# A change to a kernel

A Trainium2 kernel in Tile. Each change is traced through the code before it is run; then its result is given, and at the end why.

## The inputs

From the reference program:

~~~python
D_MODEL = 1024
BATCH = 1
SEQ = 512
DEPTH = 2
GRID_W = 64
CTX_LEN = 256
RWKV_WIDTH = D_MODEL // 2
HEAD_DIM = 64
RWKV_HEADS = RWKV_WIDTH // HEAD_DIM
LORA_W = 64
LORA_A = 64
LORA_G = 128
DECAY_SCALE = 0.606531
GN_EPS = 6.4e-4
RWKV_COLS = 3 * RWKV_WIDTH + 2 * LORA_W + 2 * LORA_A + LORA_G
RWKV_SPLITS = (RWKV_WIDTH, 2 * RWKV_WIDTH, 3 * RWKV_WIDTH, 3 * RWKV_WIDTH + LORA_W, 3 * RWKV_WIDTH + 2 * LORA_W,
               3 * RWKV_WIDTH + 2 * LORA_W + LORA_A, 3 * RWKV_WIDTH + 2 * LORA_W + 2 * LORA_A)
HYENA_WIDTH = D_MODEL // 2
HYENA_COLS = 3 * HYENA_WIDTH
FILTER_BANDS = 16
FILTER_EMB = 1 + 2 * FILTER_BANDS
FILTER_HIDDEN = 64
HYENA_MIN_DECAY = math.log(1e-2) / 1.5
HYENA_MAX_DECAY = math.log(1e-2) / 0.3
GATE_COLS = 2 * D_MODEL
PROJ_COLS = RWKV_COLS + HYENA_COLS + GATE_COLS
N_EXPERTS = 16
N_GROUPS = 4
EXPERTS_PER_GROUP = N_EXPERTS // N_GROUPS
TOP_K = 2
D_EXPERT = D_MODEL
MOE_BLOCK = 128
ALPHA = (2 * DEPTH) ** 0.25
LN_EPS = 1e-5
~~~

The reference program's inputs, by name, type and shape:

~~~text
x: float32 [1, 512, 1024]
c: float32 [1, 1024]
ctx: float32 [1, 256, 1024]
c_ctx: float32 [1024]
w_mod: float32 [2, 1024, 6144]
b_mod: float32 [2, 6144]
w_in: float32 [2, 1024, 5504]
rwkv_mu: float32 [2, 1920]
rwkv_w0: float32 [2, 2, 512]
rwkv_w2: float32 [2, 2, 64, 512]
rwkv_a0: float32 [2, 2, 512]
rwkv_a2: float32 [2, 2, 64, 512]
rwkv_g2: float32 [2, 128, 512]
rwkv_k_k: float32 [2, 512]
rwkv_k_a: float32 [2, 512]
rwkv_r_k: float32 [2, 512]
rwkv_lnx_g: float32 [2, 512]
rwkv_lnx_b: float32 [2, 512]
hy_conv_w: float32 [2, 3, 1536]
hy_conv_b: float32 [2, 1536]
hy_f_w1: float32 [2, 33, 64]
hy_f_b1: float32 [2, 64]
hy_f_w2: float32 [2, 64, 64]
hy_f_b2: float32 [2, 64]
hy_f_w3: float32 [2, 64, 64]
hy_f_b3: float32 [2, 64]
hy_f_wout: float32 [2, 64, 512]
hy_freq: float32 [2, 64]
hy_bias: float32 [2, 512]
w_branch: float32 [2, 2, 512, 1024]
w_out: float32 [2, 1024, 1024]
ln_g: float32 [2, 2, 1024]
ln_b: float32 [2, 2, 1024]
w_router: float32 [1024, 16]
router_bias: float32 [16]
w_gate: float32 [2, 16, 1024, 1024]
w_up: float32 [2, 16, 1024, 1024]
w_down: float32 [2, 16, 1024, 1024]
~~~

## The kernel

This version passes the check below. Parts that the changes do not touch are left out, as marked.

~~~python
import math
from contextlib import ExitStack
import numpy as np
import concourse.bass as bass
from concourse import mybir
F32 = mybir.dt.float32
F32R = mybir.dt.float32r
I32 = mybir.dt.int32
AF = mybir.ActivationFunctionType
ALU = mybir.AluOpType
AX = mybir.AxisListType
PSUM = bass.MemoryType.PSUM
# ... lines 13 to 48 left out
def dft_tables(n, N):
# ... lines 50 to 62 left out
    inv = np.concatenate([re, im], 0)
    fwd = fwd.reshape(n // 128, 128, N).transpose(1, 0, 2)
    inv = inv.reshape(N // 128, 128, n).transpose(1, 0, 2)
    return fwd.astype(np.float32), inv.astype(np.float32)
def shape_constants():
    C = {}
# ... lines 69 to 75 left out
    C["ident"] = np.eye(128, dtype=np.float32)
# ... lines 77 to 87 left out
    for n in (NLAT, NCTX):
# ... lines 89 to 92 left out
        ze.append(np.concatenate([tt[:, None], np.cos(ang), -np.sin(ang)], -1).astype(np.float32).T)
        dist = np.abs(pos - n // 2) * np.float32(2.0 / n)
        deltas = np.abs(np.linspace(math.log(1e-2) / 1.5, math.log(1e-2) / 0.3, 512, dtype=np.float32))
        de.append(np.exp(-dist[:, None] * deltas[None, :]).astype(np.float32).reshape(n // 128, 128, 512))
# ... lines 97 to 100 left out
    r = np.zeros((128, 512), np.float32)
# ... lines 102 to 108 left out
    caps = np.zeros((128, 2, 3, 16), np.float32)
# ... lines 110 to 114 left out
    C["caps"] = caps.reshape(128, -1)
    C["tokid"] = (np.arange(128)[:, None] + 128 * np.arange(6)[None, :]).astype(np.float32)
    return {k: np.ascontiguousarray(v, dtype=np.float32) for k, v in C.items()}
class Rwkv:
    def __init__(self, tc, nc, C, pools, emit_ctx=True):
# ... lines 120 to 128 stand in the diff
        self.PT, self.TT = {}, {}
        for d in range(2):
            for i in range(self.RING):
                t = pool.tile([128, 8, 65], F32, name=f"P{d}{i}", tag=f"P{d}{i}")
# ... lines 133 to 149 stand in the diff
        rkk = w.tile([128, 3, 4, 128], F32, name="rkk", tag="rkk")
        nc.sync.dma_start(rkk, C['rkk'][pr])
        rT, kT, kkT = rkk[:, 0], rkk[:, 1], rkk[:, 2]
# ... lines 153 to 164 stand in the diff
            nc.vector.tensor_tensor_scan(cf, C['scan'], tf, 0.0, ALU.mult, ALU.add)
        else:
            nc.vector.tensor_tensor_scan(cf[:, ::-1], C['scan'], tf[:, ::-1], 0.0, ALU.mult, ALU.add)
        P = self.PT[d, i % self.RING]
        o = 1 if d == 0 else 0
        nc.scalar.activation(P[:, :, o:o+64], cum, AF.Exp, scale=-DS/2)
        iP = w.tile([128, 4, 128], F32, name="iP", tag="iP")
        nc.scalar.activation(iP.rearrange("p a (c t) -> p (a c) t", t=64), cum, AF.Exp, scale=DS/2)
        g = w.tile([128, 4, 128], F32, name="g", tag="g")
        for j in range(4):
            nc.scalar.activation(g[:, j, :], ta[:, j, :], AF.Identity, bias=C['ka0'][:, j:j+1], scale=C['ka1'][:, j:j+1])
        an = ta
        nc.gpsimd.tensor_scalar(an, ta, -0.5, -0.5, ALU.mult, ALU.add)
# ... lines 178 to 184 stand in the diff
            return ap if d == 0 else ap[:, :, :, ::-1]
        TT = self.TT[d, i % self.RING]
        T = [TT[:, c] for c in range(2)]
        Pv = P.rearrange("p (j c) t -> p c j t", c=2)
        cjt = lambda ap: ap.rearrange("p j (c t) -> p c j t", t=64)
        rev = slice(None) if d == 0 else slice(None, None, -1)
        po = 0 if d == 0 else 1
        for h in range(2):
            hs = slice(64*h, 64*h+64)
            if emit:
# ... lines 195 to 218 stand in the diff
                pE4 = pE.rearrange("p j (b t) -> p j b t", t=64); pO4 = pO.rearrange("p j (b t) -> p j b t", t=64)
                Ud = U[:, d, c]
                T4 = T[c].rearrange("p j h (b t) -> p j h b t", t=64)
                nc.scalar.copy(Ud[0:64, js, 0:64], pE[0:64, :, 0:64])
                nc.scalar.copy(T[c][64:128, js, 0, 0:64], pE[64:128, :, 0:64])
                nc.scalar.copy(Ud[64:128, js, 64:128], pO[64:128, :, 128:192])
                nc.scalar.copy(T[c][0:64, js, 1, 128:192], pO[0:64, :, 128:192])
                if emit:
                    me = M[:, 1:3].rearrange("p b t -> p (b t)")[:, None, :]; mo = M[:, 0:2].rearrange("p b t -> p (b t)")[:, None, :]
                    nc.vector.tensor_tensor(Ud[0:64, js, 64:192], pE[0:64, :, 64:192], me[0:64].to_broadcast([64, 2, 128]), ALU.mult)
                    nc.vector.tensor_tensor(T[c][64:128, js, 0, 64:192], pE[64:128, :, 64:192], me[64:128].to_broadcast([64, 2, 128]), ALU.mult)
                    nc.vector.tensor_tensor(T[c][0:64, js, 1, 0:128], pO[0:64, :, 0:128], mo[0:64].to_broadcast([64, 2, 128]), ALU.mult)
                    m1 = M[:, None, 1, :]; m0 = M[:, None, 0, :]
                    nc.vector.tensor_tensor(Ud[64:128, js, 0:64], pO[64:128, :, 64:128], m1[64:128].to_broadcast([64, 2, 64]), ALU.mult)
                    nc.vector.tensor_tensor(Ud[64:128, js, 128:192], pO[64:128, :, 0:64], m0[64:128].to_broadcast([64, 2, 64]), ALU.mult)
                else:
                    m0 = M[:, None, 0, :]
                    lo, hi = slice(0, 64), slice(64, 128)
# ... lines 237 to 244 stand in the diff
        ip = pl['inv']
        Uh = U.rearrange("p d c j x -> p (d c j) x")
        tt, stt = nc.vector.tensor_tensor, nc.vector.scalar_tensor_tensor
        cols = C['cols']
# ... lines 249 to 252 left out
        for i in range(2):
            S = ip.tile([128, 16, 32], F32, name="S", tag="S", bufs=2)
            src = fv(flat(Uh), 128 + 32 * i, [(1, 16), (192, 16), (16, 2)])
            nc.vector.transpose(S.rearrange("p t (h a) -> p t h a", a=2), src)
# ... lines 257 to 273 left out
        for b, n in ((4, 2), (8, 1)):
            st, bb = 34 * b, b * b
            for second in range(2):
                for q in range(n):
                    o = q * st
# ... lines 279 to 283 left out
                if second:
                    for q in range(n):
                        nc.vector.tensor_reduce(fv(Xf, q * st + 16 * b, [(16, b), (1, b)]), fv(tmp, q * bb * b, [(bb, b), (b, b), (1, b)]), AX.X, ALU.add)
# ... lines 287 to 295 left out
        W = self.W
        psm = pl['psi']
        half = lambda h: slice(64 * h, 64 * h + 64)
        pw = [psm.tile([128, 16, 16], F32, name="pw", tag=f"psi{h}") for h in range(2)]
        for e in range(2):
            for hc in range(16):
                for h in range(2):
                    q = slice(64 * h + 32 * e, 64 * h + 32 * e + 32)
                    nc.tensor.matmul(pw[h][q, hc], Uh[q, hc, 128 + 32 * e:160 + 32 * e], ZT[q, hc, 0:16], start=True, stop=True)
        for h in range(2):
            nc.scalar.copy(W[half(h), :, 0:16], pw[h][half(h)])
        pz = [psm.tile([128, 16, 16], F32, name="pz", tag=f"psi{h}") for h in range(2)]
        for e in range(2):
            for hc in range(16):
                for h in range(2):
                    q = slice(64 * h + 32 * e, 64 * h + 32 * e + 32)
                    nc.tensor.matmul(pz[h][q, hc], W[q, hc], Z[q, hc, 16:32], start=True, stop=True)
# ... lines 313 to 317 left out
        pw = [psm.tile([128, 16, 32], F32, name="pw", tag=f"psi{h}") for h in range(2)]
        for hc in range(16):
            for h in range(2):
                lo, hi = slice(64 * h, 64 * h + 32), slice(64 * h + 32, 64 * h + 64)
                nc.tensor.matmul(pw[h][hi, hc], Uh[lo, hc, 160:192], ZT[lo, hc], start=True, stop=True)
        for h in range(2):
            lo, hi = slice(64 * h, 64 * h + 32), slice(64 * h + 32, 64 * h + 64)
            nc.scalar.copy(WT[hi], pw[h][hi])
            nc.vector.tensor_copy(Uh[lo, :, 128:160], Z[lo])
            nc.vector.tensor_copy(Uh[hi, :, 160:192], Z[hi])
        pz = [psm.tile([128, 16, 32], F32, name="pz", tag=f"psi{h}") for h in range(2)]
        for hc in range(16):
            for h in range(2):
                lo, hi = slice(64 * h, 64 * h + 32), slice(64 * h + 32, 64 * h + 64)
                nc.tensor.matmul(pz[h][lo, hc], WT[hi, hc], Z[hi, hc], start=True, stop=True)
        for h in range(2):
            lo = slice(64 * h, 64 * h + 32)
            nc.scalar.copy(Uh[lo, :, 160:192], pz[h][lo])
# ... lines 336 to 343 stand in the diff
        nc.sync.dma_start(R[64:128, :, 0, :], V[64:128])
        nc.sync.dma_start(R[0:64, :, 1, :], V[0:64])
    def start(self):
        nc = self.nc
        self.R = {}
        for d, ch in ((0, 0), (1, 3)):
            R = self.pools['R'].tile([128, 4, 2, 64], F32, name=f"R{d}", tag=f"R{d}")
            nc.vector.memset(R[0:64, :, 0, :], 0.0)
            nc.vector.memset(R[64:128, :, 1, :], 0.0)
            self.load_V(d, ch, R)
            self.R[d] = R
# ... lines 355 to 357 left out
    def chain(self, B, step, n):
        nc, C, pl = self.nc, self.C, self.pools
        for d in range(2):
            pos = 2*n + step
            seq = self.order(d)
            chunk = seq[pos]
            c = chunk % 2
# ... lines 365 to 427 stand in the diff
    def __init__(self, tc, A, dbg=None):
        self.tc, self.nc, self.A = tc, tc.nc, A
        self.dbg = dbg or {}
        self.stop = self.dbg.get("stop")
    def hilo(self, hi, lo, src):
        self.nc.scalar.copy(hi, src)
        self.nc.vector.tensor_tensor(lo, src, f32(hi), ALU.subtract)
    def mm3(self, out, lh, ll, rh, rl, first, last):
        mm = self.nc.tensor.matmul
        mm(out, lh, rh, start=first, stop=False)
        mm(out, lh, rl, start=False, stop=False)
        mm(out, ll, rh, start=False, stop=last)
# ... lines 440 to 442 left out
    def run(self):
        with ExitStack() as st:
            self.g = st.enter_context(self.tc.tile_pool(name="glob", bufs=1))
            self.dr = st.enter_context(self.tc.tile_pool(name="dr", bufs=1, space=DRAM))
# ... lines 447 to 455 left out
    def setup(self):
        nc, A = self.nc, self.A
        self.C = C = {}
        for k in ("ident", "maskR", "scan", "cols", "i16", "bones", "sel4", "caps"):
# ... lines 460 to 463 left out
        for l in range(2):
# ... lines 465 to 473 left out
            self.par.append(p)
            self.dpar.append(d)
# ... lines 476 to 493 left out
    def layer(self, l):
# ... lines 495 to 498 left out
        with ExitStack() as st:
            self.mix_st = st.enter_context(ExitStack())
            self.mix = self.mix_st.enter_context(tc.tile_pool(name="mix", bufs=1, side="right"))
            with ExitStack() as s2:
                self.project(l, s2)
            if self.stop == ("B", l):
# ... lines 505 to 509 left out
            with ExitStack() as s2:
                self.merge(l, s2, st)
# ... lines 512 to 515 left out
    def mod(self, l):
        nc, C, A = self.nc, self.C, self.A
        with ExitStack() as st:
            wr = st.enter_context(self.tc.tile_pool(name="mraw", bufs=3))
            wh = st.enter_context(self.tc.tile_pool(name="mhl", bufs=3))
            sm = st.enter_context(self.tc.tile_pool(name="msm", bufs=2))
            ps = st.enter_context(self.tc.tile_pool(name="mps", bufs=2, space=PSUM))
            pt = st.enter_context(self.tc.tile_pool(name="mpt", bufs=1, space=PSUM))
# ... lines 524 to 529 left out
            for n in range(12):
                raw = wr.tile([128, 8, 512], F32, name="raw", tag="raw")
                (nc.sync if n % 2 == 0 else nc.scalar).dma_start(raw, A["w_mod"][l, n])
                acc = ps.tile([4, 512], F32, name="acc", tag="acc")
                for k2 in range(4):
                    hi = wh.tile([128, 2, 512], F32R, name="hi", tag="hi")
                    lo = wh.tile([128, 2, 512], F32R, name="lo", tag="lo")
                    self.hilo(hi, lo, raw[:, 2 * k2:2 * k2 + 2])
                    for i in range(2):
                        k = 2 * k2 + i
                        nc.tensor.matmul(acc, self.c4[:, k, :], hi[:, i], start=(k == 0), stop=False)
                        nc.tensor.matmul(acc[0:2], self.c4[:, k, 0:2], lo[:, i], start=False, stop=(k == 7))
                row = sm.tile([4, 512], F32, name="row", tag="row")
                nc.scalar.copy(row, acc)
# ... lines 544 to 547 left out
            nc.vector.tensor_tensor(m, pm, bm[:, :, None].to_broadcast([128, 48, 2]), ALU.add)
            for b in (8, 32):
                nc.vector.tensor_scalar(m[:, b:b + 8], m[:, b:b + 8], 1.0, None, ALU.add)
            pr = ps.tile([96, 128], F32, name="pr", tag="acc")
            mm_ = sm.tile([128, 2, 48], F32, name="mm_", tag="mm_")
            nc.vector.tensor_copy(mm_, m.rearrange("p b s -> p s b"))
            nc.tensor.transpose(pr, mm_.rearrange("p s b -> p (s b)"), C["ident"])
            rs = sm.tile([96, 128], F32, name="rs", tag="rs")
            nc.vector.tensor_copy(rs, pr)
            nc.sync.dma_start(self.modrow[l].rearrange("s b c -> (s b) c"), rs)
        self.dump(f"d_mod{l}", self.modT[l])
    def project(self, l, st):
        nc, C, A, tc = self.nc, self.C, self.A, self.tc
        par, dpar, m = self.par[l], self.dpar[l], self.modT[l]
        pool = lambda name, bufs, **kw: st.enter_context(tc.tile_pool(name=name, bufs=bufs, **kw))
        xp, xin, wr, wh, sg = pool("xT", 1), pool("xin", 2), pool("braw", 4), pool("bhl", 2), pool("bst", 2)
        ps = pool("bps", 2, space=PSUM)
# ... lines 565 to 574 stand in the diff
            xb = {}
            for tb in tbs:
                xb[tb] = xin.tile([128, 1024], F32, name="xb", tag="xb", bufs=4)
                nc.sync.dma_start(xb[tb], self.xsrc(l, tb))
            n = 128 * len(tbs)
            c0 = 128 * tbs[0]
            for k in range(8):
                p = ps.tile([128, 512], F32, name="pl", tag="pl")
                for i, tb in enumerate(tbs):
                    nc.tensor.transpose(p[:, 128 * i:128 * i + 128], xb[tb][:, 128 * k:128 * k + 128], C["ident"])
# ... lines 585 to 587 left out
        def block(b, ctx):
            raw = wr.tile([128, 8, 128], F32, name="raw", tag="raw")
            (nc.sync if b % 2 == 0 else nc.scalar).dma_start(raw, A["w_in"][l, b])
            hi = wh.tile([128, 8, 128], F32R, name="hi", tag="hi")
            lo = wh.tile([128, 8, 128], F32R, name="lo", tag="lo")
            self.hilo(hi, lo, raw)
            pl = ps.tile([128, 512], F32, name="pl", tag="pl")
            px = ps.tile([128, 256], F32, name="px", tag="px") if ctx else None
            L, X = slice(256, 768), slice(0, 256)
            for k in range(8):
                f, e = k == 0, k == 7
                mm = nc.tensor.matmul
                mm(pl, hi[:, k], xh[:, k, L], start=f, stop=False)
                mm(pl, hi[:, k], xl[:, k, L], start=False, stop=False)
                if ctx:
                    mm(px, hi[:, k], xh[:, k, X], start=f, stop=False)
                    mm(px, hi[:, k], xl[:, k, X], start=False, stop=False)
                mm(pl, lo[:, k], xh[:, k, L], start=False, stop=e)
                if ctx:
                    mm(px, lo[:, k], xh[:, k, X], start=False, stop=e)
            return pl, px
        stt = nc.vector.scalar_tensor_tensor
        def shift(b, pl, px, dst):
            om, mu = dpar[:, b:b + 1], par[:, P_MU + b:P_MU + b + 1]
            nc.scalar.activation(dst[:, 256:768], pl, AF.Identity, scale=om)
            if px is not None:
                nc.scalar.activation(dst[:, 0:256], px, AF.Identity, scale=om)
# ... lines 615 to 617 left out
            for p0, p1 in zip(cuts, cuts[1:]):
                P = slice(p0, p1)
                qd = (a + p0) // 480
                v, d = pl[P], dst[P, 256:768]
# ... lines 622 to 626 left out
                stt(d, v, mu[P], d, ALU.mult, ALU.add)
                if px is not None:
                    v, d = px[P], dst[P, 0:256]
                    v, d = (v[:, 0:255], d[:, 1:256]) if a + p0 < 960 else (v[:, 1:256], d[:, 0:255])
                    stt(d, v, mu[P], d, ALU.mult, ALU.add)
        def conv(h, pl, px, dst):
            cw = lambda i: par[:, P_CW + 12 * i + h:P_CW + 12 * i + h + 1]
            cb = par[:, P_CB + h:P_CB + h + 1]
            for p, a, n in ((pl, 256, 512), (px, 0, 256)):
                if p is None:
                    continue
                nc.scalar.activation(dst[:, a:a + n], p, AF.Identity, scale=cw(1), bias=cb)
                stt(dst[:, a + 1:a + n], p[:, 0:n - 1], cw(0), dst[:, a + 1:a + n], ALU.mult, ALU.add)
                stt(dst[:, a:a + n - 1], p[:, 1:n], cw(2), dst[:, a:a + n - 1], ALU.mult, ALU.add)
        on = self.ctx_on
        T = slice(0 if on else 256, 768)
# ... lines 643 to 645 left out
        for b, dst, fn in ((12, self.lw, AF.Tanh), (13, self.la, None), (14, self.lg, AF.Sigmoid)):
            cx = on or b < 14
            shift(b, *block(b, cx), dst)
            if fn is not None:
                S = slice(0 if cx else 256, 768)
                nc.scalar.activation(dst[:, S], dst[:, S], fn)
        for j in range(4):
# ... lines 653 to 656 left out
            kk, t = st_tile("kk"), st_tile("t0")
            nc.scalar.activation(kk, k, AF.Square, scale=par[:, P_KK + j:P_KK + j + 1])
            for a, n in full:
                p = ps.tile([128, 512], F32, name="pq", tag="pq")
# ... lines 661 to 666 left out
            for i, src in ((0, r), (1, k), (2, kk)):
                q0 = p0 if i == 0 else 0
                nc.sync.dma_start(self.rkk[q0:6, :, i, j, :].rearrange("q p t -> p q t"),
                                  src[:, 128 * q0:768].rearrange("p (q t) -> p q t", t=128))
            tf, tb = st_tile("tf"), st_tile("tb")
# ... lines 672 to 679 stand in the diff
            nc.vector.tensor_tensor(tb[:, T], r[:, T], k[:, T], ALU.mult)
            nc.vector.tensor_tensor(tb[:, T], tb[:, T], tf[:, T], ALU.mult)
            rb = sg.tile([128, 128], F32, name="rb", tag="rb")
            nc.vector.tensor_scalar(rb, C["bones"], par[:, P_RK + j:P_RK + j + 1], None, ALU.mult)
            for a, n in segs:
                p = ps.tile([128, 512], F32, name="pq", tag="pq")
                nc.tensor.matmul(p[:, :n], rb, tb[:, a:a + n], start=True, stop=True)
                nc.vector.tensor_tensor(tf[:, a:a + n], p[:, :n], v[:, a:a + n], ALU.mult)
            a = T.start
            nc.sync.dma_start(self.bvd[2 * j:2 * j + 2, :, a:768].rearrange("h c t -> (h c) t"), tf[:, a:768])
            for rev, dd in ((False, self.Vd), (True, self.Vr)):
                vt = st_tile("vt")
                if rev:
                    vr = st_tile("vr")
                    nc.scalar.copy(vr, v[:, ::-1])
                for a, n in full:
                    p = ps.tile([128, 512], F32, name="pq", tag="pq")
                    for i in range(n // 128):
                        src = (vr if rev else v)[:, a + 128 * i:a + 128 * i + 128]
                        nc.tensor.transpose(p[:, 128 * i:128 * i + 128], src, C["ident"])
                    nc.scalar.copy(vt[:, a:a + n], p[:, :n])
                v4 = vt.rearrange("p (b h c) -> p b h c", h=2, c=64)
                for c2 in range(2):
                    for h in range(2):
                        dst = dd[1 - c2 if rev else c2::2, 64 * (1 - h):64 * (1 - h) + 64, j, :].rearrange("b t c -> t b c")
                        src = v4[64 * c2:64 * c2 + 64, :, h, :]
                        if rev:
                            src = src[:, ::-1]
                        nc.sync.dma_start(dst, src)
        for j in range(4):
# ... lines 710 to 713 left out
            nc.vector.tensor_tensor(z[:, T], uv[:, T], u1[:, T], ALU.mult)
            nc.sync.dma_start(self.zd[j][:, T], z[:, T])
            conv(j, *block(15 + j, on), u0)
            nc.sync.dma_start(self.x0d[j][:, T], u0[:, T])
        for j in range(16):
            gs = st_tile("t0")
            pl, px = block(27 + j, on)
            nc.scalar.activation(gs[:, 256:768], pl, AF.Sigmoid)
            if on:
                nc.scalar.activation(gs[:, 0:256], px, AF.Sigmoid)
            nc.sync.dma_start(self.gd[j][:, T], gs[:, T])
        for nm, src in (("lw", self.lw), ("la", self.la), ("lg", self.lg)):
            self.dump(f"d_{nm}{l}", src)
        for nm, src in (("rkk", self.rkk), ("Vd", self.Vd), ("bvd", self.bvd), ("zd", self.zd), ("x0d", self.x0d), ("gd", self.gd)):
            self.dump(f"d_{nm}{l}", src)
    def xsrc(self, l, tb):
        if l == 0:
            return self.A["ctx"][128 * tb:128 * tb + 128] if tb < 2 else self.A["x"][128 * (tb - 2):128 * (tb - 2) + 128]
        return self.xd[tb]
# ... lines 733 to 740 stand in the diff
                 ka0=dp[:, 31:35], ka1=dp[:, 35:39], Y=self.Y, ident=C["ident"], maskR=C["maskR4"], scan=C["scan"], cols=C["cols"], i16=C["i16"])
        Rwkv(tc, nc, c, pools, emit_ctx=self.ctx_on).run()
        if f"d_Y{l}" in self.A:
            a = 0 if self.ctx_on else 4
            nc.sync.dma_start(self.A[f"d_Y{l}"][:, a:], self.Y[:, a:])
    def merge(self, l, st, outer):
        nc, C, A, tc = self.nc, self.C, self.A, self.tc
# ... lines 748 to 753 left out
        with ExitStack() as s2:
# ... lines 755 to 768 left out
            mg = st.enter_context(tc.tile_pool(name="mg", bufs=1, side="right"))
            mh = mg.tile([128, 8, NTOK], F32R, name="mh", tag="mh")
            ml = mg.tile([128, 8, NTOK], F32R, name="ml", tag="ml")
            wr, wh, sg = pool(s2, "draw", 2), pool(s2, "dhl", 2), pool(s2, "dst", 2)
            ps = pool(s2, "dps", 2, space=PSUM)
            for db in range(8):
                w = wr.tile([128, 2, 4, 128], F32, name="wb", tag="wb")
                nc.sync.dma_start(w, A["w_branch"][l, db])
                hi = wh.tile([128, 2, 4, 128], F32R, name="hi", tag="hi")
                lo = wh.tile([128, 2, 4, 128], F32R, name="lo", tag="lo")
                self.hilo(hi, lo, w)
# ... lines 780 to 783 left out
                for a, n in segs:
                    p = [ps.tile([128, 512], F32, name=f"pb{i}", tag=f"pb{i}") for i in range(2)]
                    for i in range(2):
                        for k in range(4):
                            self.mm3(p[i][:, :n], hi[:, i, k], lo[:, i, k], yh[i][:, k, a:a + n], yl[i][:, k, a:a + n], k == 0, k == 3)
                    S = slice(a, a + n)
# ... lines 790 to 793 left out
        wr, wh, sg, rp = pool(st, "oraw", 2), pool(st, "ohl", 3), pool(st, "ost", 2), pool(st, "orow", 1)
        ps, po = pool(st, "ops", 1, space=PSUM), pool(st, "opo", 6, space=PSUM)
# ... lines 796 to 801 left out
        nc.scalar.dma_start(lng, A["ln_g"][l, 0][None, :].to_broadcast([128, 1024]))
        nc.scalar.dma_start(lnb, A["ln_b"][l, 0][None, :].to_broadcast([128, 1024]))
# ... lines 804 to 809 left out
        for h in range(2):
            H = slice(512 * h, 512 * h + 512)
            p = {tb: po.tile([128, 512], F32, name="po", tag="po") for tb in tbs}
            for q in range(4):
# ... lines 814 to 818 left out
                for tb in tbs:
                    K = slice(128 * tb, 128 * tb + 128)
# ... lines 821 to 827 left out
        for tb in tbs:
# ... lines 829 to 836 left out
            for q in range(2):
                p = ps.tile([128, 4, 128], F32, name="ph", tag="ph")
                for i in range(4):
                    k = 4 * q + i
                    nc.tensor.transpose(p[:, i], h_[:, 128 * k:128 * k + 128], C["ident"])
# ... lines 842 to 867 left out
    def rwkv_out(self, l, st, yh, yl):
        nc, C, tc = self.nc, self.C, self.tc
        par = self.par[l]
        on = self.ctx_on
        sg = st.enter_context(tc.tile_pool(name="fst", bufs=2))
        s1 = st.enter_context(tc.tile_pool(name="fs1", bufs=1))
        ps = st.enter_context(tc.tile_pool(name="fps", bufs=2, space=PSUM))
# ... lines 875 to 878 left out
        Y = self.Y[:, c0:].rearrange("p c j x -> p (c j) x")
# ... lines 880 to 897 left out
                    nc.tensor.transpose(p[:, i], self.Y[:, 4 * cg + i, 2 * jp:2 * jp + 2], C["ident"])
# ... lines 899 to 915 left out
    def hyena(self, l, st, yh, yl):
        nc, C, A, tc = self.nc, self.C, self.A, self.tc
# ... lines 918 to 921 left out
        ps, pz = pool("hps", 2, space=PSUM), pool("hpz", 1, space=PSUM)
# ... lines 923 to 988 left out
                    nc.tensor.transpose(p[:, 128 * j:128 * j + 128], zt[:, j, 128 * b:128 * b + 128], C["ident"])
# ... lines 990 to 1045 left out
    def moe(self, l, st):
        nc, C, A, tc = self.nc, self.C, self.A, self.tc
# ... lines 1048 to 1058 left out
        R = lambda shape, name, dt=F32: rt.tile(shape, dt, name=name, tag=name)
# ... lines 1060 to 1065 left out
        with ExitStack() as s2:
            tp = pool(s2, "rtmp", 1)
            ps = pool(s2, "rps", 1, space=PSUM)
            Q = lambda shape, name: tp.tile(shape, F32, name=name, tag=name)
# ... lines 1070 to 1093 left out
            G = 4 * nb
            hi, lo = Q([128, G, 2], "hi"), Q([128, G, 2], "lo")
# ... lines 1096 to 1196 left out
            od = Q([128, 16], "od")
# ... lines 1198 to 1209 left out
            bk, rw = Q([128, 2, nb], "bk"), Q([128, 2, nb], "rw")
# ... lines 1211 to 1235 left out
        with ExitStack() as s2:
            P = dict(wh=pool(s2, "ehl", 4), x=pool(s2, "ex", 2), a=pool(s2, "ea", 2), pg=pool(s2, "epg", 2, space=PSUM), wr=wr)
# ... lines 1238 to 1249 left out
        with ExitStack() as s2:
# ... lines 1251 to 1258 left out
            for tb in range(b0, 6):
                y = []
                for i in range(2):
                    y.append(sg.tile([128, 1024], F32, name=f"y{i}", tag=f"y{i}"))
# ... lines 1263 to 1273 left out
    def expert(self, l, P, ev, idx, out):
        nc, C, A = self.nc, self.C, self.A
        n = len(idx)
        xh, xl, ah, al = [], [], [], []
        for u in range(n):
            xg = P["x"].tile([128, 1024], F32, name="xg", tag="xg")
            nc.gpsimd.indirect_dma_start(out=xg, out_offset=None, in_=self.hd, in_offset=bass.IndirectOffsetOnAxis(ap=idx[u], axis=0))
            xh.append(P["x"].tile([128, 8, 128], F32R, name="xh", tag="xh", bufs=3))
            xl.append(P["x"].tile([128, 8, 128], F32R, name="xl", tag="xl", bufs=3))
# ... lines 1283 to 1286 left out
                    nc.tensor.transpose(p[:, i], xg[:, 128 * k:128 * k + 128], C["ident"])
                self.hilo(xh[u][:, 4 * q:4 * q + 4], xl[u][:, 4 * q:4 * q + 4], p)
            ah.append(P["a"].tile([128, 8, 128], F32R, name="ah", tag="ah"))
            al.append(P["a"].tile([128, 8, 128], F32R, name="al", tag="al"))
        def chunk(c, lh, ll, tag):
# ... lines 1292 to 1294 left out
            for s in range(4):
                hi = P["wh"].tile([128, 2, 512], F32R, name="hi", tag="hi")
                lo = P["wh"].tile([128, 2, 512], F32R, name="lo", tag="lo")
# ... lines 1298 to 1312 left out
                    nc.tensor.transpose(p[:, i], a[:, 128 * i:128 * i + 128], C["ident"])
# ... lines 1314 to 1360 left out
    arrays, A = {}, {}
    for k, v in {**layout(inputs), **shape_constants()}.items():
        arrays["in_" + k] = v
        A[k] = nc.dram_tensor("in_" + k, v.shape, mybir.dt.from_np(v.dtype), kind="ExternalInput").ap()
# ... lines 1365 to 1369 left out
~~~

## The check

Each version is built for the chip and then run in the instruction-level simulator with its race detector on. The run must end, and the outputs must be finite and agree with the reference within bounds. A version can fail by a data race, a semaphore race, a deadlock, NaN or inf, wrong values, a read of memory that it has not written, or a refusal by the build. The simulator fills memory that was never written with NaN and refuses most reads of bytes that still belong to an earlier tile. Tile gives a tile its slot at its first write; tiles of one tag take their slots in the order in which the code first writes them, while other ready work may be reordered; a deadlock over slots is found when the kernel is built.

## Change 1, to the kernel above

~~~diff
--- before.py
+++ after.py
@@ -120,9 +120,10 @@
         self.tc, self.nc, self.C = tc, nc, C
         self.pools = pools
         self.emit_ctx = emit_ctx
-    RING = 3
-    AHEAD = 2
-    CD = 1
+    RING = 2
+    AHEAD = 1
+    CD = 0
+    NK2 = 2
     def setup(self):
         nc, C = self.nc, self.C
         pool = self.pools['st']
@@ -133,17 +134,30 @@
                 nc.vector.memset(t[:, :, 0 if d == 0 else 64], 1.0)
                 self.PT[d, i] = t
                 t = pool.tile([128, 2, 4, 2, 192], F32, name=f"T{d}{i}", tag=f"T{d}{i}")
+                nc.vector.memset(t.rearrange("p c j h x -> p (c j h x)"), 0.0)
                 for c in range(2):
                     nc.gpsimd.tensor_copy(t[0:64, c, :, 0, 0:64], C['ident'][0:64, None, 0:64].to_broadcast([64, 4, 64]))
                     nc.gpsimd.tensor_copy(t[64:128, c, :, 1, 128:192], C['ident'][64:128, None, 64:128].to_broadcast([64, 4, 64]))
                 self.TT[d, i] = t
         self.W = pool.tile([128, 16, 32], F32, name="W", tag="W")
         nc.vector.memset(self.W, 0.0)
-    def jit(self, B, d, i):
+        self.Us = [pool.tile([128, 2, 2, 4, 192], F32, name=f"U{i}", tag=f"U{i}") for i in range(self.RING)]
+        for t in self.Us if not self.emit_ctx else ():
+            nc.gpsimd.memset(t.rearrange("p d c j x -> p (d c j x)"), 0.0)
+        self.K2, self.nk2 = [], 0
+        for i in range(self.NK2):
+            t = pool.tile([128, 2, 4, 2, 2, 64], F32, name=f"K2{i}", tag=f"K2{i}")
+            nc.vector.memset(t.rearrange("p c j h q x -> p (c j h q x)"), 0.0)
+            self.K2.append(t)
+        self.PB, self.SB = [], []
+        for d in range(2):
+            for l, n in ((self.PB, "PB"), (self.SB, "SB")):
+                t = pool.tile([128, 4, 128], F32, name=f"{n}{d}", tag=f"{n}{d}")
+                nc.vector.memset(t, 0.0)
+                l.append(t)
+    def front(self, B, d, i):
+        nc, C, pl = self.nc, self.C, self.pools
         pr = B['pr'][d]
-        self._jit(B, d, pr, i)
-    def _jit(self, B, d, pr, i):
-        nc, C, pl = self.nc, self.C, self.pools
         t0 = 128 * pr
         emit = self.emit_ctx or pr >= 2
         w = pl['w']
@@ -153,12 +167,12 @@
         tw = w.tile([128, 4, 128], F32, name="tw", tag="tw")
         ta = w.tile([128, 4, 128], F32, name="ta", tag="ta")
         for (dst, wt, src, b) in ((tw, C['w2'], C['lw'], C['w0h']), (ta, C['a2'], C['la'], C['a0h'])):
-            ps = pl['psm'].tile([128, 4, 128], F32, name="psl", tag="psm")
+            ps = pl['psl'].tile([128, 4, 128], F32, name="psl", tag="psl")
             for j in range(4):
-                nc.tensor.matmul(ps[:, j, :], wt[64*d:64*d+64, 128*j:128*j+128], src[64*d:64*d+64, t0:t0+128], start=True, stop=True)
+                nc.tensor.matmul(ps[:, j, :], wt[:, d, 128*j:128*j+128], src[:, t0:t0+128], start=True, stop=True)
             for j in range(4):
                 nc.scalar.activation(dst[:, j, :], ps[:, j, :], AF.Tanh, bias=b[:, 4*d+j:4*d+j+1], scale=0.5)
-        nc.gpsimd.tensor_scalar(tw, tw, 1.0, None, ALU.add)
+        nc.gpsimd.tensor_scalar(tw, tw, 1.0, 1.0, ALU.mult, ALU.add)
         cum = tw.rearrange("p j (c t) -> p (j c) t", t=64)
         cf = tf = tw.rearrange("p a b -> p (a b)")
         if d == 0:
@@ -178,7 +192,8 @@
         kkiP = w.tile([128, 4, 128], F32, name="kkiP", tag="kkiP")
         nc.gpsimd.tensor_tensor(kkiP, kkT, iP, ALU.mult)
         nc.gpsimd.tensor_tensor(iP, kT, iP, ALU.mult)
-        K2 = pl['k2'].tile([128, 2, 4, 3, 64], F32, name="K2", tag="K2")
+        K2 = self.K2[self.nk2 % len(self.K2)]
+        self.nk2 += 1
         def jct(ap):
             return ap.rearrange("p j (c t) -> p j c t", t=64)
         def od(ap):
@@ -195,24 +210,30 @@
                 nc.vector.tensor_tensor(TT[hs, :, :, h, 64:128], cjt(rT[hs]), Pv[hs, :, :, o:o+64], ALU.mult)
             ko = 128 if h == 0 else 0
             nc.gpsimd.tensor_tensor(TT[hs, :, :, h, ko:ko+64][:, :, :, rev], cjt(kkT[hs]), Pv[hs, :, :, po:po+64], ALU.mult)
-        nc.vector.tensor_tensor(od(K2[:, :, :, 1, :].rearrange("p c j t -> p j c t")), jct(iP), jct(g), ALU.mult)
-        nc.vector.tensor_tensor(od(K2[0:64, :, :, 0, :].rearrange("p c j t -> p j c t")), jct(kkiP)[0:64], jct(an)[0:64], ALU.mult)
-        nc.vector.tensor_tensor(od(K2[64:128, :, :, 2, :].rearrange("p c j t -> p j c t")), jct(kkiP)[64:128], jct(an)[64:128], ALU.mult)
-        U = B['U']
+        lo, hi = slice(0, 64), slice(64, 128)
+        for h, hs, s0, s1 in ((0, lo, 0, 1), (1, hi, 1, 0)):
+            dst = lambda q: od(K2[hs, :, :, h, q, :].rearrange("p c j t -> p j c t"))
+            nc.vector.tensor_tensor(dst(s1), jct(iP)[hs], jct(g)[hs], ALU.mult)
+            nc.vector.tensor_tensor(dst(s0), jct(kkiP)[hs], jct(an)[hs], ALU.mult)
+        B['T'][d], B['P'][d], B['K2'][d] = T, P, K2
+    def back(self, B, d, i):
+        nc, C, pl = self.nc, self.C, self.pools
+        emit = self.emit_ctx or B['pr'][d] >= 2
+        U, T, K2 = B['U'], B['T'][d], B['K2'][d]
         for c in range(2):
             for jp in range(2):
                 pE = pl['psm'].tile([128, 2, 256], F32, name="pE", tag="psm")
                 pO = pl['psm'].tile([128, 2, 256], F32, name="pO", tag="psm")
                 for jj in range(2):
                     j = 2*jp + jj
-                    lE = K2[0:64, c, j, 0:2, :]; lO = K2[64:128, c, j, 1:3, :]
+                    lE = K2[:, c, j, 0]; lO = K2[:, c, j, 1]
                     if emit:
-                        nc.tensor.matmul(pE[:, jj, 0:192], lE, T[c][0:64, j, 0, :], start=True, stop=True)
-                        nc.tensor.matmul(pO[:, jj, 0:192], lO, T[c][64:128, j, 1, :], start=True, stop=True)
+                        nc.tensor.matmul(pE[:, jj, 0:192], lE, T[c][:, j, 0, :], start=True, stop=True)
+                        nc.tensor.matmul(pO[:, jj, 0:192], lO, T[c][:, j, 1, :], start=True, stop=True)
                     else:
                         v3 = lambda ap: ap.rearrange("p (b t) -> p b t", t=64)[:, ::2, :]
-                        nc.tensor.matmul(v3(pE[:, jj, 0:192]), lE, v3(T[c][0:64, j, 0, :]), start=True, stop=True)
-                        nc.tensor.matmul(v3(pO[:, jj, 0:192]), lO, v3(T[c][64:128, j, 1, :]), start=True, stop=True)
+                        nc.tensor.matmul(v3(pE[:, jj, 0:192]), lE, v3(T[c][:, j, 0, :]), start=True, stop=True)
+                        nc.tensor.matmul(v3(pO[:, jj, 0:192]), lO, v3(T[c][:, j, 1, :]), start=True, stop=True)
                 js = slice(2*jp, 2*jp+2)
                 M = C['maskR'][:, d]
                 b4 = lambda ap: ap.rearrange("p j (b t) -> p j b t", t=64)
@@ -237,8 +258,6 @@
                     for (dst, src, ps_) in ((Ud[0:64, js, 128:192], pE[0:64, :, 128:192], lo), (T[c][64:128, js, 0, 128:192], pE[64:128, :, 128:192], hi),
                                             (T[c][0:64, js, 1, 0:64], pO[0:64, :, 0:64], lo), (Ud[64:128, js, 128:192], pO[64:128, :, 0:64], hi)):
                         nc.vector.tensor_tensor(dst, src, m0[ps_].to_broadcast([64, 2, 64]), ALU.mult)
-        B['T'][d] = T
-        B['P'][d] = P
     def inverse(self, B):
         nc, C, pl = self.nc, self.C, self.pools
         U = B['U']
@@ -336,8 +355,8 @@
     def new(self, n):
         fp = n
         bp = (1 - n) if n < 2 else 5 - (n - 2)
-        U = self.pools['U'].tile([128, 2, 2, 4, 192], F32, name="U", tag="U")
-        return dict(U=U, T={}, P={}, pr=(fp, bp))
+        U = self.Us[n % self.RING]
+        return dict(U=U, T={}, P={}, K2={}, pr=(fp, bp))
     def load_V(self, d, chunk, R):
         nc, C = self.nc, self.C
         V = C['Vr' if d else 'Vd'][chunk]
@@ -365,63 +384,67 @@
             emit = self.emit_ctx or chunk >= 4
             R = self.R[d]; T = B['T'][d][c]; U = B['U'][:, d, c]; P = B['P'][d]
             x = d if self.CD else 0
-            pE = pl['psC'].tile([128, 2, 4, 64], F32, name=f"cE{d}", tag=f"cE{x}")
-            pO = pl['psC'].tile([128, 2, 4, 64], F32, name=f"cO{d}", tag=f"cO{x}")
+            lo, hi = slice(0, 64), slice(64, 128)
+            mm = nc.tensor.matmul
+            pA = pl['psC'].tile([128, 4, 128], F32, name="pA", tag=f"cA{x}")
+            pB = pl['psC'].tile([128, 4, 128], F32, name="pB", tag=f"cB{x}")
             for j in range(4):
-                nc.tensor.matmul(pE[64:128, 0, j], T[:, j, 0, 128:192], R[:, j, 0], start=True, stop=True)
-                nc.tensor.matmul(pO[0:64, 0, j], T[:, j, 1, 0:64], R[:, j, 1], start=True, stop=True)
-            Psb = pl['c'].tile([128, 4, 64], F32, name=f"Ps{d}", tag=f"Ps{d}")
-            nc.scalar.copy(Psb[0:64], pE[64:128, 0])
-            nc.vector.tensor_copy(Psb[64:128], pO[0:64, 0])
+                mm(pA[lo, j, lo], T[:, j, 0, 128:192], R[:, j, 0], start=True, stop=True)
+                mm(pA[hi, j, hi], T[:, j, 1, 0:64], R[:, j, 1], start=True, stop=True)
+            PB, SB = self.PB[d], self.SB[d]
+            nc.scalar.copy(PB[lo, :, lo], pA[lo, :, lo])
+            nc.vector.tensor_copy(PB[hi, :, hi], pA[hi, :, hi])
             last = pos == 11
+            if emit:
+                ts_ = ((slice(0, 128), slice(0, 128)), (slice(64, 192), slice(0, 128)))
+            else:
+                ts_ = ((slice(0, 64), lo), (slice(128, 192), hi))
             for j in range(4):
-                nc.tensor.matmul(pE[0:64, 0, j], U[0:64, j, 128:192], Psb[0:64, j], start=True, stop=True)
-                nc.tensor.matmul(pO[64:128, 0, j], U[64:128, j, 128:192], Psb[64:128, j], start=True, stop=True)
-            SA = pl['c'].tile([128, 4, 64], F32, name=f"SA{d}", tag=f"SA{d}")
-            nc.scalar.copy(SA[0:64], pE[0:64, 0])
-            nc.vector.tensor_copy(SA[64:128], pO[64:128, 0])
-            if emit:
-                eT, oT, eo, oo, eU, oU = slice(0, 128), slice(64, 192), slice(0, 128), slice(0, 128), slice(0, 128), slice(0, 128)
-            else:
-                eT, oT, eo, oo, eU, oU = slice(0, 64), slice(128, 192), slice(0, 64), slice(64, 128), slice(0, 64), slice(64, 128)
+                for h in range(2):
+                    mm(pB[ts_[h][1], j, 64*h:64*h+64], T[:, j, h, ts_[h][0]], R[:, j, h], start=(j + h == 0), stop=False, skip_group_check=True)
             for j in range(4):
-                nc.tensor.matmul(pE[eo, 1, j], T[:, j, 0, eT], R[:, j, 0], start=(j == 0), stop=False, skip_group_check=True)
-                nc.tensor.matmul(pO[oo, 1, j], T[:, j, 1, oT], R[:, j, 1], start=(j == 0), stop=False, skip_group_check=True)
+                mm(pA[lo, j], U[:, j, 128:192], PB[:, j], start=True, stop=True)
+            nc.scalar.copy(SB[lo, :, lo], pA[lo, :, lo])
+            nc.vector.tensor_copy(SB[hi, :, hi], pA[lo, :, hi])
             for j in range(4):
-                nc.tensor.matmul(pE[eo, 1, j], U[0:64, j, eU], SA[0:64, j], start=False, stop=(j == 3), skip_group_check=True)
-                nc.tensor.matmul(pO[oo, 1, j], U[64:128, j, oU], SA[64:128, j], start=False, stop=(j == 3), skip_group_check=True)
+                mm(pB[:, j], U[:, j, 0:128], SB[:, j], start=False, stop=(j == 3), skip_group_check=True)
+            pE, pO = pB[:, :, lo], pB[:, :, hi]
             if not last:
                 Rn = pl['R'].tile([128, 4, 2, 64], F32, name=f"R{d}", tag=f"R{d}")
                 self.load_V(d, seq[pos+1], Rn)
                 li = 64 if d == 0 else 0
                 Pv = P.rearrange("p (j c) t -> p j c t", c=2)[:, :, c, li:li+1]
-                nc.vector.tensor_tensor(Rn[0:64, :, 0, :], pE[0:64, 1], Pv[0:64].to_broadcast([64, 4, 64]), ALU.mult)
-                nc.vector.tensor_tensor(Rn[64:128, :, 1, :], pO[64:128, 1], Pv[64:128].to_broadcast([64, 4, 64]), ALU.mult)
+                nc.vector.tensor_tensor(Rn[0:64, :, 0, :], pE[0:64], Pv[0:64].to_broadcast([64, 4, 64]), ALU.mult)
+                nc.vector.tensor_tensor(Rn[64:128, :, 1, :], pO[64:128], Pv[64:128].to_broadcast([64, 4, 64]), ALU.mult)
                 self.R[d] = Rn
             if emit:
                 Y = C['Y']
                 if chunk in self.seen:
-                    nc.vector.tensor_tensor(Y[64:128, chunk], pE[64:128, 1], Y[64:128, chunk], ALU.add)
-                    nc.vector.tensor_tensor(Y[0:64, chunk], pO[0:64, 1], Y[0:64, chunk], ALU.add)
+                    nc.vector.tensor_tensor(Y[64:128, chunk], pE[64:128], Y[64:128, chunk], ALU.add)
+                    nc.vector.tensor_tensor(Y[0:64, chunk], pO[0:64], Y[0:64, chunk], ALU.add)
                 else:
-                    nc.scalar.copy(Y[64:128, chunk], pE[64:128, 1])
-                    nc.scalar.copy(Y[0:64, chunk], pO[0:64, 1])
+                    nc.scalar.copy(Y[64:128, chunk], pE[64:128])
+                    nc.scalar.copy(Y[0:64, chunk], pO[0:64])
                     self.seen.add(chunk)
     def run(self):
         self.setup()
         self.start()
-        def prep(n):
-            B = self.new(n)
+        B = {n: self.new(n) for n in range(6)}
+        self.front(B[0], 0, 0)
+        for n in range(6):
             for d in range(2):
-                self.jit(B, d, n)
-            self.inverse(B)
-            return B
-        B = {n: prep(n) for n in range(self.AHEAD)}
-        for n in range(6):
-            if n + self.AHEAD < 6:
-                B[n + self.AHEAD] = prep(n + self.AHEAD)
-            for step in range(2):
-                self.chain(B[n], step, n)
+                if d == 0:
+                    self.front(B[n], 1, n)
+                elif n < 5:
+                    self.front(B[n + 1], 0, n + 1)
+                self.back(B[n], d, n)
+                if d == 0 and n:
+                    self.chain2(B[n - 1], n - 1)
+            self.inverse(B[n])
+        self.chain2(B[5], 5)
+    def chain2(self, B, n):
+        for step in range(2):
+            self.chain(B, step, n)
 def f32(ap):
     return ap.bitcast(F32)
 class Kern:
@@ -565,10 +588,12 @@
         self.lw = self.mix.tile([128, NTOK], F32, name="lw", tag="lw")
         self.la = self.mix.tile([128, NTOK], F32, name="la", tag="la")
         self.lg = self.mix.tile([128, NTOK], F32, name="lg", tag="lg")
-        self.w2 = self.mix.tile([128, 512], F32, name="w2", tag="w2")
-        self.a2 = self.mix.tile([128, 512], F32, name="a2", tag="a2")
+        self.w2 = self.mix.tile([128, 2, 512], F32, name="w2", tag="w2")
+        self.a2 = self.mix.tile([128, 2, 512], F32, name="a2", tag="a2")
         for t, k in ((self.w2, "w2"), (self.a2, "a2")):
-            nc.sync.dma_start(t, A[k][l])
+            nc.vector.memset(t, 0.0)
+            for d in range(2):
+                nc.sync.dma_start(t[64 * d:64 * d + 64, d], A[k][l][64 * d:64 * d + 64])
         xh = xp.tile([128, 8, NTOK], F32R, name="xh", tag="xh")
         xl = xp.tile([128, 8, NTOK], F32R, name="xl", tag="xl")
         for s, tbs in ((1, (0, 1)), (0, (2, 3, 4, 5))):
@@ -672,8 +697,8 @@
             for d, dst in ((0, tf), (1, tb)):
                 for a, n in segs:
                     p = ps.tile([128, 512], F32, name="pq", tag="pq")
-                    nc.tensor.matmul(p[:, :n], self.a2[64 * d:64 * d + 64, 128 * j:128 * j + 128],
-                                     self.la[64 * d:64 * d + 64, a:a + n], start=True, stop=True)
+                    nc.tensor.matmul(p[:, :n], self.a2[:, d, 128 * j:128 * j + 128],
+                                     self.la[:, a:a + n], start=True, stop=True)
                     nc.scalar.activation(dst[:, a:a + n], p[:, :n], AF.Tanh, scale=0.5, bias=dpar[:, 23 + 4 * d + j:24 + 4 * d + j])
             nc.gpsimd.tensor_tensor(tf[:, T], tf[:, T], tb[:, T], ALU.add)
             nc.vector.tensor_scalar(tf[:, T], tf[:, T], dpar[:, 35 + j:36 + j], dpar[:, 39 + j:40 + j], ALU.mult, ALU.add)
@@ -733,8 +758,8 @@
     def rwkv(self, l, st):
         nc, C, tc = self.nc, self.C, self.tc
         pool = lambda name, bufs, **kw: st.enter_context(tc.tile_pool(name=name, bufs=bufs, **kw))
-        pools = dict(st=pool("rst", 1), w=pool("rw", 1), c=pool("rc", 1), k2=pool("rk2", 1), U=pool("rU", Rwkv.RING), R=pool("rR", 2), inv=pool("rinv", 1),
-                     psm=pool("rpm", 2, space=PSUM), psi=pool("rpi", 1, space=PSUM), psC=pool("rpC", 1, space=PSUM))
+        pools = dict(st=pool("rst", 1), w=pool("rw", 1), R=pool("rR", 2), inv=pool("rinv", 1),
+                     psm=pool("rpm", 3, space=PSUM), psi=pool("rpi", 1, space=PSUM), psl=pool("rpl", 1, space=PSUM), psC=pool("rpC", 1, space=PSUM))
         self.Y = self.mix.tile([128, 12, 4, 64], F32, name="Y", tag="Y")
         dp = self.dpar[l]
         c = dict(rkk=self.rkk, Vd=self.Vd, Vr=self.Vr, lw=self.lw, la=self.la, w2=self.w2, a2=self.a2, w0h=dp[:, 15:23], a0h=dp[:, 23:31],
~~~

### Trace

1. Hunks in order.
- Constants: RING 2, AHEAD 1, CD 0, NK2 2. PT and TT slots are `i % 2`; the psC tags are cA0 and cB0.
- `setup`: memset of TT. Persistent `Us[0..1]` (memset only when `emit_ctx` is false), `K2[0..1]` [128,2,4,2,2,64], PB/SB [128,4,128], all zeroed. `jit` becomes `front`.
- `front`: new pool psl, K=128 matmuls on padded w2/a2, gpsimd mult-add.
- K2 taken by `nk2 % 2` and written per head.
- `back`: K=128 matmuls into pE/pO (tag psm).
- `new`: U from `Us[n % 2]`.
- `chain`: pA/pB replace cE/cO, PB/SB replace Ps/SA.
- `run`: new order.
- `project`: w2/a2 become [128,2,512], memset plus two DMAs, K=128 matmul.
- Pools: psm 3, psi 1, psl 1, psC 1.

2. PSUM space: psm 3 banks ([128,2,256] fp32 = 2 KiB each), psi two tags = 2, psl 1, psC cA0 + cB0 = 2. Total 8 of 8, which fits. SBUF per partition: TT 4 × 12288, down from 6; U 2 × 12288, down from 3; K2 16384 against 6144; PB/SB 8192 against 4096. The net is 36864 freed against 14336 added, plus 4096 in `mix`. `project` grows by those 4096 bytes; its total cannot be formed from the printed lines.

3. Ring order, run by hand: front(0,0) takes K2[0], front(0,1) takes K2[1], back(0,0) reads K2[0], front(1,0) rewrites K2[0], back(0,1) reads K2[1], inverse(0). Then front(1,1) takes K2[1], back(1,0), chain2(0), front(2,0). Each K2 slot is rewritten only after its `back`. front(2,0) rewrites TT[0,0] and PT[0,0] after chain2(B[0]); front(2,1) and back(2,0), which rewrite TT[1,0] and `Us[0]`, come later still. At n=5, chain2(B[4]) follows back(5,0), which writes `Us[1]`, while B[4] holds `Us[0]`. chain2(B[5]) closes after inverse(5). Tile orders these accesses by its dependency tracking.

4. Padded w2/a2: for d=0, rows 64:128 of `t[:, 0]` are zero from `nc.vector.memset(t, 0.0)`. They multiply lw/la rows 64:128, which the d=1 path already read over the same columns, so these are finite. `cx = on or b < 14` writes the context columns for both. The product equals the old one, and `tw*1+1` equals `tw+1`.

5. K2 layout: h=0 gives slot 0 = kkiP·an and slot 1 = iP·g on rows 0:64, as in the old `0:2`. h=1 gives slot 0 = iP·g and slot 1 = kkiP·an on rows 64:128, as in the old `1:3`. The other halves are never written and stay zero.

6. `back` now reads `T[c][:, j, 0, :]` over all 128 rows. Rows 64:128 of h=0 are zero from the new memset on first use. Later they hold finite values from the slot's previous `back`, multiplied by zero K2 rows. Within one (c, jp) the matmuls precede the writes to `T[c][64:128, js, 0]`, and other jp use other js. With emit false, columns 64:128 are skipped by `v3`. No NaN enters here.

7. Who writes U before `chain` reads `U[:, j, 128:192]` over 128 rows? `back` writes rows 0:64 and 64:128 at 128:192 in both branches, and `inverse` overwrites blocks of it. Each half was the old lhsT. For `U[:, j, 0:128]` with emit true, rows 0:64 get 0:64 (copy) and 64:192 (mask), and rows 64:128 get 0:64 (`m1`) and 64:128 (copy). With emit false the off blocks come from the gpsimd memset. Emit false needs pr < 2, so n = 0 and 1 for both directions (bp = 1, 0), which are the first uses of `Us[0]` and `Us[1]`. The zeros are still intact.

8. Values in pA. First round: pA[lo,j,lo] and pA[hi,j,hi], each start=True and stop=True. The second clear affects bits, not data. PB is block diagonal, with the even block on lo as before. `mm(pA[lo, j], U[:, j, 128:192], PB[:, j])` gives columns lo = U[lo]ᵀ·Ps_even and columns hi = U[hi]ᵀ·Ps_odd. SB[hi,:,hi] takes `pA[lo, :, hi]`, a partition-shifted VectorE copy of 64 channels from PSUM partition 0 to SBUF partition 64. The old line `tensor_copy(Psb[64:128], pO[0:64, 0])` had that operand form; there is one PSUM input and the partitions come from dim 0. The scalar and vector reads share bank and quadrants, and Tile serializes same-bank pairs of engines within one tile. All matmuls in pA are now K=128, so no two row tiles meet in one bank.

9. Written-bits of pB with emit true. j=0,h=0 has start=True over 128 partitions and clears all four quadrants. The other seven matmuls hit disjoint columns with clear bits and overwrite. Matmuls into pA lie between but clear only pA's bank. The final `mm(pB[:, j], U[:, j, 0:128], SB[:, j], start=False)` adds everywhere, which matches the old sums.

10. Written-bits of pB with emit false (layer with `ctx_on` false, chunks 0–3). `ts_` sends h=0 to `pB[lo, j, 0:64]` and h=1 to `pB[hi, j, 64:128]`. Only `j + h == 0` has start=True, and it writes partitions 0:64. The Trainium skill, "PSUM — Partial Sum Buffer", states that such a matmul clears bits only in the quadrants it writes, here 0 and 1. Are the bits of quadrants 2–3 clear when h=1 writes with start=False? Nothing in this trip clears them. The old code had `pO[oo, 1, j] ... start=(j == 0)` on partitions 64:128, and that clear is removed.

11. Follow it. Tag cB0 has one buffer, so every trip uses the same bank. In trip pos=0, d=0, the last matmuls write `pB[:, j]` over 128 partitions and all 512 columns, setting every bit. In trip pos=0, d=1, h=1 writes `pB[hi, j, 64:128]` with bits set, so it adds onto the previous trip's result. That result is the odd-head state of the other direction, U-correction included, and is generally nonzero. `Rn[64:128, :, 1, :]` is computed from `pO[64:128]` and is wrong. The error accumulates over eight such trips and passes into the latent chunks' Y for odd heads.

12. How does the first such trip behave? The bank's bits in quadrants 2–3 come from earlier matmuls in that bank, whichever tile owned it. The add is done by TensorE's write; PE has no PSUM read port. Whether the simulator counts an accumulate onto an earlier tile's bytes as a read, the Trainium skill does not say. If the physical bytes persist, they are finite results from earlier phases. The unused block `pB[hi, j, lo]` likewise gathers zero onto stale data and is not read when emit is false. NaN would need unwritten words with set bits. The group check is turned off by `skip_group_check=True`.

13. That the emit-false branch runs: `emit_ctx=self.ctx_on`. The line setting `ctx_on` is left out. The `not on` handling throughout `project`, and the new memset for `not self.emit_ctx`, point to the last layer running without context output.

14. Weighing. Rings, K2, padded weights, pA and PSUM space close. The fault of steps 10–11 is certain on every schedule once the emit-false branch runs: stale finite sums are added into the odd-head state. A refusal as a stale read, or NaN, is possible only through simulator behaviour not established here. The forecast is finite but wrong outputs.

Verdict before the run: it gives wrong values (chance of passing: 10 in 100).

### Result

The version read memory that it had not written, or went out of bounds.

~~~text
RuntimeError: Attempt to read data for psum tensor pB_19956 (id: 888) accessed memory that's potentially conflicting with
  - pd_15989 (line 1319, 
~~~

## Trying a fix

Step 10 found the missing clear; step 12 left open this refusal. The add into `pB_19956` (id 888) counts as a read of words last owned by `pd_15989` (line 1319), where the message is cut. A repair must clear the bits of partitions 64:128 before their first write, or set their words to zero first.

~~~diff
--- before.py
+++ after.py
@@ -402,5 +402,5 @@
             for j in range(4):
                 for h in range(2):
-                    mm(pB[ts_[h][1], j, 64*h:64*h+64], T[:, j, h, ts_[h][0]], R[:, j, h], start=(j + h == 0), stop=False, skip_group_check=True)
+                    mm(pB[ts_[h][1], j, 64*h:64*h+64], T[:, j, h, ts_[h][0]], R[:, j, h], start=(j == 0 and (h == 0 or not emit)), stop=False, skip_group_check=True)
             for j in range(4):
                 mm(pA[lo, j], U[:, j, 128:192], PB[:, j], start=True, stop=True)
~~~

With `emit` false, h=0 clears partitions 0:64 and h=1 clears 64:128, each before any sum there, so neither clear destroys the other's group and the final `mm(pB[:, j], ...)` overwrites the two unused blocks. With `emit` true the single clear is unchanged. No tile or space is added. The risk left is a second fault later in the layer without context output, which the stop hid; its operands trace as written. Chance of passing: 88 in 100.

The patched version passed the check.

The pass confirms that h=1's own clear at j=0 is enough, with the final full-width `mm(pB[:, j], ...)` left as it was. It cures the fault, adds no wait and gives up no part of the change. The `emit` true flags are as before. The printed part of the message does not name the instruction that reads; that it is this accumulate follows from the code and from the pass. The patched version was not run on a chip. The printed code shows no second place to mend.

## Why change 1 failed

The rule comes from the Trainium skill, "PSUM — Partial Sum Buffer": a starting matmul clears written-bits only in the quadrants it writes, and a later one with `start=False` adds where the bit is set. In the kernel before the change, `pO[oo, 1, j]` had its own `start=(j == 0)`. By the skill page a chip would add stale sums into the odd-head state without an error (not run).

The trace in hindsight. Steps 10 and 11 hold. Step 11 followed the fault from the second trip ("pos=0, d=1"), and step 12 left open how the simulator treats the first. Step 14 then forecast finite but wrong outputs, which assumes that the run reaches the comparison.

The check's text says that the simulator refuses most reads of bytes still belonging to an earlier tile. Each trip takes a new `pB` tile, and an add needs the old value, so refusal ranked above wrong values.

No later instruction uses the block `pB[hi, j, lo]` when `emit` is false, as step 12 says, but the last `mm(pB[:, j], ..., start=False)` of the trip is itself an add onto it wherever bits are set. In the patched version those bits are clear, and the block is overwritten. Step 2 omitted two freed PT tiles, 4160 bytes, without effect. The trace named no second fault, and the patched version showed none.

To carry over. When two accumulation groups are merged into one PSUM tile, check in every branch that each quadrant written with `start=False` was cleared by a starting matmul in that tile's life before its first such write, or that its words were set to zero first. Where neither holds, trace the first trip: where the bits are still set and the bytes still belong to an earlier tile, the add falls on that tile's bytes, and the simulator refuses it as a stale read.
